# A change to a kernel

A Trainium2 kernel in raw Bass. Each change is traced through the code before it is run; then its result is given, and at the end why.

## The inputs

From the reference program:

~~~python
D_MODEL = 1024
BATCH = 1
SEQ = 256
DEPTH = 2
DEC_BATCH = 8
DEC_SEQ = 1
PAST_LEN = 1024
PAGE_SIZE = 128
N_MIXERS = 2
N_CONV_LAYERS = (DEPTH + 1) // 2
N_ATTN_LAYERS = DEPTH // 2
PLE_DIM = 256
EPS = 1e-6
D_CONV = D_MODEL
CONV_WIDTH = 31
N_HEADS = 16
QK_NOPE_DIM = 64
QK_ROPE_DIM = 32
V_HEAD_DIM = 64
Q_LORA = 384
KV_LORA = 256
ROPE_THETA = 10000.0
ATTN_SCALE = 1.0 / math.sqrt(QK_NOPE_DIM + QK_ROPE_DIM)
Q_BLOCK = 128
N_GROUPS = 4
EXPERTS_PER_GROUP = 8
N_EXPERTS = N_GROUPS * EXPERTS_PER_GROUP
TOP_K = 2
D_EXPERT = 256
kernel_name = "hybrid_conv_mla_hmoe_decode_step"
~~~

The reference program's inputs, by name, type and shape:

~~~text
x_prompt: float32 [1, 256, 1024]
x_sample: float32 [8, 1, 1024]
p_prompt: float32 [2, 1, 256, 256]
p_sample: float32 [2, 8, 1, 256]
state_conv: float32 [1, 8, 30, 1024]
cache_ckv: float32 [80, 1, 128, 256]
cache_kpe: float32 [80, 1, 128, 32]
page_table: int32 [8, 8]
norm_mix: float32 [2, 1024]
norm_ffn: float32 [2, 1024]
norm_final: float32 [1024]
conv_w_pw1: float32 [1, 1024, 2048]
conv_b_pw1: float32 [1, 2048]
conv_w_dw: float32 [1, 31, 1024]
conv_b_dw: float32 [1, 1024]
conv_ln_g: float32 [1, 1024]
conv_ln_b: float32 [1, 1024]
conv_w_pw2: float32 [1, 1024, 1024]
mla_w_dq: float32 [1, 1024, 384]
mla_g_q: float32 [1, 384]
mla_w_uq: float32 [1, 384, 1536]
mla_w_dkv: float32 [1, 1024, 288]
mla_g_kv: float32 [1, 256]
mla_w_uk: float32 [1, 256, 16, 64]
mla_w_uv: float32 [1, 256, 16, 64]
mla_w_o: float32 [1, 1024, 1024]
moe_w_group: float32 [2, 1024, 4]
moe_b_group: float32 [2, 4]
moe_w_expert: float32 [2, 1024, 32]
moe_b_expert: float32 [2, 32]
moe_w_gate: float32 [2, 32, 1024, 256]
moe_w_up: float32 [2, 32, 1024, 256]
moe_w_down: float32 [2, 32, 256, 1024]
ple_w_in: float32 [2, 256, 1024]
ple_g: float32 [2, 1024]
ple_w_gate: float32 [2, 1024, 1024]
~~~

## The kernel

This version passes the check below. Parts that the changes do not touch are left out, as marked.

~~~python
from contextlib import ExitStack
import numpy as np
import concourse.bass as bass
from concourse import mybir
F32 = mybir.dt.float32
I32 = mybir.dt.int32
U32 = mybir.dt.uint32
ALU = mybir.AluOpType
ACT = mybir.ActivationFunctionType
AX = mybir.AxisListType
P = 128
D = 1024
KD = D // P
TP, TS = 256, 8
T = TP + TS
TILES = [(0, 128), (128, 128), (256, TS)]
EPS = 1e-6
CW = 31
# ... lines 19 to 34 left out
SB = 4
# ... lines 36 to 40 left out
NSLOT = 9
ARENA = 21840
C_ID, C_ONE, C_TRI, C_ROT, C_COS, C_SIN = 0, 128, 256, 384, 512, 512 + T
C_MASK = C_SIN + T
C_IOTA = C_MASK + 384
C_GRP = C_IOTA + NPAIR
C_XW = C_GRP + E
# ... lines 48 to 63 stand in the diff
G_DQ = G_PLE0 + 5
G_DKV, G_UQ, G_UK, G_UV, G_WO = G_DQ + 2, G_DQ + 4, G_DQ + 7, G_DQ + 8, G_DQ + 9
G_MOE1 = G_WO + 4
G_PLE1 = G_MOE1 + 3 * E
NPIECE = G_PLE1 + 5
G_MOE, G_PLE = [G_MOE0, G_MOE1], [G_PLE0, G_PLE1]
ASIDE = [(E - 2, 2), (E - 1, 2), (E - 1, 0), (E - 1, 1)]
SKIPPED = [G_MOE[l] + 3 * e + c for l in range(2) for e, c in ASIDE]
def arrivals(g):
    return 16 * (g // NSLOT + 1 - sum(x % NSLOT == g % NSLOT and x < g for x in SKIPPED))
# ... lines 74 to 76 left out
for _name, _c in [("n0", 8), ("ln", 8), ("n1", 8), ("n2", 8), ("n3", 8), ("q", KQ), ("kv", KK), ("n4", 8), ("n5", 8),
                  ("n6", 8)]:
    NORMS.append(_name if _name != 'ln' else 'lnv')
    SQ[_name] = _n
    _n += _c
def constants():
    c = np.zeros((P, C_ALL), np.float32)
    i = np.arange(P)
    c[:, C_ID:C_ID + P] = np.eye(P)
# ... lines 86 to 92 left out
    pos = np.concatenate([np.arange(TP), np.full(TS, PAST)]).astype(np.float32)
    freq = np.power(np.float32(10000.0), -np.arange(DR // 2, dtype=np.float32) / np.float32(DR // 2))
    ang = (pos[None, :] * freq[i % (DR // 2)][:, None]).astype(np.float32)
    c[:, C_COS:C_COS + T] = np.cos(ang)
    c[:, C_SIN:C_SIN + T] = np.sin(ang)
    later = np.where(i[None, :] > i[:, None], NEG, 0)
    c[:, C_MASK:C_MASK + P] = later
    c[:, C_MASK + 2 * P:C_MASK + 3 * P] = later
    c[:, C_IOTA:C_IOTA + NPAIR] = np.arange(NPAIR)
# ... lines 102 to 108 stand in the diff
    NPOOL = a["cache_ckv"].shape[0]
    with ExitStack() as ctx:
        def sb(name, shape, dt=F32):
            return ctx.enter_context(nc.sbuf_tensor(name, shape, dt))
        def sem(name):
            return ctx.enter_context(nc.semaphore(name))
        ring = sb("ring", [P, NSLOT, SLOT])
        cst = sb("cst", [P, C_ALL])
        hT = sb("hT", [P, KD, T])
        xn_sq = sb("xn_sq", [P, 2, KD, T])
        xnT, sq = xn_sq[:, 0], xn_sq[:, 1]
# ... lines 120 to 125 stand in the diff
        pages = sb("pages", [1, TS * PAGES], I32)
        arena = sb("arena", [P, ARENA])
        bank = [ctx.enter_context(nc.psum_tensor(f"bank{i}", [P, 512], F32)) for i in range(8)]
        def place(at, *shape):
            n = int(np.prod(shape))
            v = arena[:, at:at + n]
            if len(shape) == 2:
                v = v.rearrange("p (a b) -> p a b", a=shape[0])
# ... lines 134 to 147 stand in the diff
        R, _ = place(0, 3, 2, D)
        XGT, q = place(3 * SLOT, KD, XCOLS)
        q_xe = q
        xe, q = place(q, 3, KD, W)
# ... lines 152 to 154 left out
        orow, q = place(q, 3, D // 2)
# ... lines 156 to 158 left out
        assert q <= ARENA
        rt = {}
        for name, n in (("L", G + E), ("gl8", 8), ("gmx", 8), ("em", E), ("G32", E), ("emx", 8), ("M1", E), ("M2", E),
                        ("M", E), ("pos", E), ("ex", 5), ("eidx", 2), ("gidx", 1), ("gsum", 1), ("den", 1), ("ridx", 2), ("w1", 1),
                        ("w2", 1), ("slot1", 1), ("slot2", 1)):
            rt[name] = sb("rt_" + name, [P, 3, n])
        gix = sb("gix", [P, 3, 8], U32)
        eix = sb("eix", [P, 3, 8], U32)
        rcol = sb("rcol", [P, 3])
        cnt = sb("cnt", [P, E])
        incl = sb("incl", [P, E])
        off = sb("off", [P, E])
        most = sb("most", [P, 1])
        offI = sb("offI", [P, E], I32)
        mostI = sb("mostI", [P, 1], I32)
        xst = sb("xst", [P, NXW, E])
        xstI = sb("xstI", [P, NXW, E], I32)
        idx = [sb(f"idx{i}", [P, 3, 2], U32) for i in range(2)]
# ... lines 177 to 201 left out
        pnew, q2 = place(q2, TS)
        assert q2 <= q3
        q = q3
        PTn = wdw[0:TS, 0:P]
# ... lines 206 to 211 left out
        assert q2 <= b2
# ... lines 213 to 215 left out
        assert q <= ARENA, q
        page1 = xn_sq[:].rearrange("p a b c -> p (a b c)")[:, 0:PAGES * 2 * KL].rearrange("p (g f) -> p g f", g=PAGES)
        CKX = [page0, page1] + [ring[:, i:i + 2, :].rearrange("p a b -> p (a b)").rearrange("p (g f) -> p g f", g=PAGES)
                                for i in (G_UQ % NSLOT, G_UQ % NSLOT + 2)]
        CKT = [x[:, :, KL:2 * KL].rearrange("p g (k t) -> p g k t", k=KK) for x in CKX]
        ident = cst[:, C_ID:C_ID + P]
        ones = cst[:, C_ONE:C_ONE + P]
        tri = cst[:, C_TRI:C_TRI + P]
        full = [sem(f"bank_full{i}") for i in range(8)]
        free = [sem(f"bank_free{i}") for i in range(8)]
        w_in = [sem(f"w_in{i}") for i in range(NSLOT)]
# ... lines 227 to 232 stand in the diff
        s_xn = sem("xn_chunks")
        s_rs = sem("roots")
        s_inv = sem("inverse_roots")
# ... lines 236 to 250 stand in the diff
        s_hot = sem("pair_masks")
        s_w = sem("pair_gates")
        s_slot = sem("pair_slots")
        s_S = sem("selection")
# ... lines 255 to 271 left out
        x_w, x_xe, x_gu, x_sg, x_hid, x_tr, x_ht, x_dn, x_out, x_row = (
            [sem(f"x{i}_{n}") for i in range(2)] for n in
# ... lines 274 to 277 left out
        s_ckin = [sem(f"cache{i}") for i in range(SB)]
# ... lines 279 to 283 left out
        taken, used, turn = {}, [0] * 8, [0]
        def open_bank(pe, key):
            b = turn[0] % 8
            turn[0] += 1
            taken[key] = (b, used[b])
            if used[b]:
                pe.wait_ge(free[b], used[b])
            used[b] += 1
            return bank[b]
        def is_full(key):
            return full[taken[key][0]]
        def arrive(eng, key):
            b, u = taken[key]
            eng.wait_ge(full[b], u + 1)
            return bank[b]
        def is_free(key):
            return free[taken[key][0]]
        def freed(eng, key):
            b, u = taken[key]
            eng.wait_ge(free[b], u + 1)
        def slot(g):
            return ring[:, g % NSLOT, :]
        def landed(eng, g):
            eng.wait_ge(w_in[g % NSLOT], arrivals(g))
        def experts(eng, body):
            for j in range(3):
                body(0, j)
            with eng.Fori(1, E // 3) as it:
# ... lines 312 to 315 left out
        def gu_slots(l, it, j):
            if isinstance(it, int) and 3 * it + j == E - 1:
                return aside_gu
            g = (G_MOE[l] + 3 * j) % NSLOT
            return ring[:, g:g + 2, :]
        def stored(layers, j):
            return 32 * layers * len(range(j, E, 3))
        erow = erows.rearrange("(e w) (c d) -> e w c d", e=E, c=2)
# ... lines 324 to 329 stand in the diff
        @block.tensor
        def _(pe):
            pe.wait_ge(s_cst, 16)
            def sum_squares(key, src, n, base):
                ps = open_bank(pe, key)
                for k in range(n):
                    pe.wait_ge(s_sq, base + k + 1)
                    t = mm(ps[:, 0:T], ones, src[:, k, :], start=(k == 0), stop=(k == n - 1))
                t.then_inc(is_full(key), 1)
            def chunk(key, n, lhs, rhs, cols=T, wait=None):
                ps = open_bank(pe, key)
                for k in range(n):
                    if wait:
                        wait(k)
# ... lines 344 to 350 stand in the diff
                    landed(pe, g)
                    def wait(k):
                        if c == 0 and kind == 0:
# ... lines 354 to 364 stand in the diff
                w = slot(g).rearrange("p (k f) -> p k f", k=KD)
                landed(pe, g)
                chunk(("pw2", m), KD, lambda k: w[:, k, (m % 2) * P:(m % 2 + 1) * P], lambda k: zT[:, k, :],
                      wait=(lambda k: pe.wait_ge(s_zs, k + 1)) if m == 0 else None)
            sum_squares("n1", sq, KD, SQ["n1"])
            def moe(l, norm):
                ps = open_bank(pe, ("router", l))
                pe.wait_ge(s_wr, 32)
                for i, (t0, n) in enumerate(TILES):
                    for k in range(KD):
                        if i == 0:
                            pe.wait_ge(s_xn, KD * norm + k + 1)
                        t = mm(ps[0:n, i * (G + E):(i + 1) * (G + E)], xnT[:, k, t0:t0 + n], wr[:, l, k, :],
                               start=(k == 0), stop=(k == KD - 1))
                t.then_inc(is_full(("router", l)), 1)
                for i, (t0, n) in enumerate(TILES):
                    for hf in range(2):
                        ps = open_bank(pe, ("row", l, i, hf))
                        for k in range(4):
                            t = tr(ps[0:n, k * P:(k + 1) * P], xnT[:, 4 * hf + k, t0:t0 + n], ident)
                        t.then_inc(is_full(("row", l, i, hf)), 1)
                ps = open_bank(pe, ("inv", l))
                pe.wait_ge(s_inv, NORMS.index("n1" if l == 0 else "n4") + 1)
                for i, (t0, n) in enumerate(TILES):
                    t = mm(ps[0:n, i:i + 1], rstd[0:1, t0:t0 + n], ones[0:1, 0:1], start=True, stop=True)
                t.then_inc(is_full(("inv", l)), 1)
                ps = open_bank(pe, ("rank", l))
                pe.wait_ge(s_hot, l + 1)
                M = rt["M"]
                for i, (t0, n) in enumerate(TILES):
                    for b in range(i + 1):
                        m = TILES[b][1]
                        mm(ps[0:n, i * E:(i + 1) * E], (tri if b == i else ones)[0:m, 0:n], M[0:m, b, :],
# ... lines 398 to 401 left out
                t.then_inc(is_full(("rank", l)), 1)
# ... lines 403 to 405 left out
                for hf in range(2):
                    for k in range(KD):
# ... lines 408 to 413 left out
                        t.then_inc(is_full(("xg", l, hf, k)), 1)
# ... lines 415 to 436 left out
                def first_half(it, j):
# ... lines 438 to 443 left out
                    else:
                        for c in range(2):
                            pe.wait_ge(w_in[(G_MOE[l] + 3 * j + c) % NSLOT], piece_turn(l, it, j, c))
                    gate_up(bank[j], xe[:, j, :, :], gu_slots(l, it, j), range(KD // 2))
                def second_half(it, j):
                    gate_up(bank[j], xe[:, j, :, :], gu_slots(l, it, j), range(KD // 2, KD)).then_inc(s_gu, 1)
                def body(it, j):
# ... lines 451 to 465 left out
                    else:
                        pe.wait_ge(w_in[(G_MOE[l] + 3 * j + 2) % NSLOT], piece_turn(l, it, j, 2))
                        w = slot(G_MOE[l] + 3 * j + 2)
                    down(bank[4 + j], hidT[:, j, :], w).then_inc(s_dn, 1)
# ... lines 470 to 479 left out
                with pe.If(pe.value_load(mostI[0:1, 0:1], min_val=0, max_val=NPAIR) > CAP):
                    for m in range(KD):
                        freed(pe, ("pin", l, m))
                    with pe.Fori(0, E) as e:
                        for i in range(NXW):
                            pe.wait_ge(x_w[l], 48 * e + 48)
                            pe.wait_ge(x_xe[l], NXW * e + (i + 1))
                            gate_up(bank[0], xe[:, 0, :, :], exw[:, 0:2, :], range(KD)).then_inc(x_gu[l], 1)
# ... lines 488 to 490 left out
                            down(bank[4], hidT[:, 0, :], exw[:, 2, :]).then_inc(x_dn[l], 1)
                ps = [open_bank(pe, ("mo", l, k)) for k in range(KD)]
                for i, (t0, n) in enumerate(TILES):
                    pe.wait_ge(s_mix, 3 * l + i + 1)
                    for k in range(KD):
                        t = tr(ps[k][:, t0:t0 + n], R[0:n, i, 0, k * P:(k + 1) * P], ident[0:n, 0:n])
                        if i == 2:
                            t.then_inc(is_full(("mo", l, k)), 1)
            def embed(l, norm):
                for m in range(KD):
# ... lines 501 to 503 left out
                    chunk(("pg", l, m), KD, lambda k: w[:, k, (m % 2) * P:(m % 2 + 1) * P], lambda k: xnT[:, k, :],
                          wait=(lambda k: pe.wait_ge(s_xn, KD * norm + k + 1)) if m == 0 else None)
# ... lines 506 to 515 left out
            for m in range(KQ):
                chunk(("cq", m), KD, lambda k: dq(k)[:, m * P:(m + 1) * P], lambda k: xnT[:, k, :],
                      wait=(lambda k: pe.wait_ge(s_xn, KD * 3 + k + 1)) if m == 0 else None)
# ... lines 519 to 528 left out
            for c in range(4):
                chunk(("qp", c), KQ, lambda k: uq[k][:, H * DN + c * P:H * DN + (c + 1) * P], lambda k: cqT[:, k, :],
                      wait=(lambda k: pe.wait_ge(s_cq, k + 1)) if c == 0 else None)
# ... lines 532 to 540 left out
            for c in range(KD):
                chunk(("kn", c), KK, lambda k: uk[:, k, c * P:(c + 1) * P], lambda k: ckvT[:, k, 0:TP], cols=TP,
                      wait=(lambda k: pe.wait_ge(s_ck, k + 1)) if c == 0 else None)
# ... lines 544 to 550 left out
            t.then_inc(is_full("ckr"), 1)
# ... lines 552 to 554 left out
            for odd in range(2):
# ... lines 556 to 561 left out
                t.then_inc(is_full(("ql", odd)), 1)
            def scores(h):
# ... lines 564 to 575 left out
                t.then_inc(is_full(("sc", h)), 1)
            def turn_weights(h):
# ... lines 578 to 581 left out
                t.then_inc(is_full(("pt", h)), 1)
            def values(h):
# ... lines 584 to 596 left out
                if h % 2:
                    t.then_inc(is_full(("o", c)), 1)
            def sample_scores(B):
                if B == 0:
                    freed(pe, ("ql", 0))
                    freed(pe, ("ql", 1))
                    pe.wait_ge(s_qps, 4 * SB)
                for i in range(SB):
                    pe.wait_ge(s_ckin[i], 16 * PAGES * (B + 1))
                pe.wait_ge(s_kpin, 16 * PAGES * SB * (B + 1))
                for q2 in range(3):
# ... lines 608 to 618 left out
                    t.then_inc(is_full(("ss", B, q2)), 1)
            def sample_weights(B):
                pe.wait_ge(t_pe, B + 1)
                for hf in range(2):
# ... lines 623 to 625 left out
                    t.then_inc(is_full(("sp", B, hf)), 1)
                ps = open_bank(pe, ("sn", B))
                pe.wait_ge(t_pn, B + 1)
                tr(ps[0:TS, 0:P], pnew, ident).then_inc(is_full(("sn", B)), 1)
            def sample_values(B):
# ... lines 631 to 638 left out
                mm(ps[:, 0:KL], PTn, ckR[0:TS, :], start=False, stop=True).then_inc(is_full(("sv", B)), 1)
            def sample_out(B):
# ... lines 641 to 644 left out
                t.then_inc(is_full(("st", B)), 1)
# ... lines 646 to 666 left out
            t.then_inc(is_full("so"), 1)
# ... lines 668 to 681 left out
        def vcol(name, k):
            return vt[:, VCOL[name] + k:VCOL[name] + k + 1]
        @block.vector
        def _(dve):
# ... lines 686 to 690 left out
            def inverse_root(key, n):
                ps = arrive(dve, key)
                v.tensor_scalar(rstd[:], ps[:, 0:T], 1.0 / n, EPS, ALU.mult, ALU.add).then_inc(is_free(key), 1)
                dve.wait_ge(s_rs, NORMS.index(key) + 1)
                v.reciprocal(rstd[:], rstd[:]).then_inc(s_inv, 1)
                dve.wait_ge(s_inv, NORMS.index(key) + 1)
            def norm(key, gain, col):
                inverse_root(key, D)
                for k in range(KD):
                    v.scalar_tensor_tensor(out=xnT[:, k, :], in0=hT[:, k, :], scalar=vcol(gain, col + k), in1=rstd[:],
                                           op0=ALU.mult, op1=ALU.mult).then_inc(s_xn, 1)
            def gained(gain, col, k):
                v.tensor_scalar(xnT[:, k, :], hT[:, k, :], vcol(gain, col + k), None, ALU.mult).then_inc(s_xn, 1)
            def add_to_h(key, k):
                ps = arrive(dve, key)
                v.tensor_tensor(hT[:, k, :], hT[:, k, :], ps[:, 0:T], ALU.add).then_inc(is_free(key), 1)
            def add_and_gain(group, gain, col):
                for k in range(KD + 1):
                    if k < KD:
                        add_to_h(group + (k,), k)
                    if k:
                        freed(dve, group + (k - 1,))
                        gained(gain, col, k - 1)
            dve.wait_ge(s_x, 16)
            dve.wait_ge(s_vec, 16)
            norm("n0", "norm_mix", 0)
# ... lines 717 to 724 stand in the diff
                ps = arrive(dve, key)
                freed(dve, ("pw1", 1, c))
                v.scalar_tensor_tensor(out=uT[:, c, CW - 1:CW - 1 + TP], in0=ps[:, 0:TP], scalar=vcol("conv_b_pw1", c),
                                       in1=sgu[:, c % 4, 0:TP], op0=ALU.add, op1=ALU.mult)
                v.scalar_tensor_tensor(out=stT[:, c, :, CW - 1], in0=ps[:, TP:T], scalar=vcol("conv_b_pw1", c),
                                       in1=sgu[:, c % 4, TP:T], op0=ALU.add, op1=ALU.mult)\
                 .then_inc(is_free(key), 1)
            def sample_taps(c):
# ... lines 733 to 769 stand in the diff
            dve.wait_ge(s_z, KD)
            for k in range(KD):
                v.tensor_tensor(zT[:, k, :], zT[:, k, :], mu, ALU.subtract).then_inc(s_zc, 1)
            inverse_root("lnv", D)
            for k in range(KD):
                v.tensor_tensor(zT[:, k, :], zT[:, k, :], rstd[:], ALU.mult).then_inc(s_zn, 1)
            add_and_gain(("pw2",), "norm_ffn", 0)
            inverse_root("n1", D)
            def route(l):
                L, gl8, gmx, em, G32, emx, M1, M2, M, pos, ex, eidx, gidx, gsum, den, ridx, w1, w2, slot1, slot2 = (
                    rt[n] for n in ("L", "gl8", "gmx", "em", "G32", "emx", "M1", "M2", "M", "pos", "ex", "eidx", "gidx",
                                    "gsum", "den", "ridx", "w1", "w2", "slot1", "slot2"))
                iota = cst[:, C_IOTA:C_IOTA + NPAIR]
                n3 = G + E
# ... lines 784 to 790 stand in the diff
                dve.wait_ge(s_col, l + 1)
                freed(dve, ("inv", l))
                for i, (t0, n) in enumerate(TILES):
                    t = v.scalar_tensor_tensor(out=L[0:n, i, :], in0=ps[0:n, i * n3:(i + 1) * n3],
                                               scalar=rcol[0:n, i:i + 1], in1=br[0:n, l, :], op0=ALU.mult, op1=ALU.add)
                t.then_inc(is_free(key), 1)
# ... lines 797 to 805 left out
                step(v.tensor_tensor(G32[:], cst[:, C_GRP:C_GRP + E].unsqueeze(1).to_broadcast([P, 3, E]),
                                     gidx[:].to_broadcast([P, 3, E]), ALU.is_equal))
                step(v.tensor_tensor(em[:], L[:, :, G:n3], G32[:], ALU.mult))
                step(v.tensor_scalar(pos[:], G32[:], BIG, -BIG, ALU.mult, ALU.add))
                step(v.tensor_tensor(em[:], em[:], pos[:], ALU.add))
# ... lines 811 to 817 left out
                io = cst[:, C_IOTA:C_IOTA + E].unsqueeze(1).to_broadcast([P, 3, E])
                v.tensor_tensor(M1[:], io, eidx[:, :, 0:1].to_broadcast([P, 3, E]), ALU.is_equal)
                step(v.tensor_tensor(M2[:], io, eidx[:, :, 1:2].to_broadcast([P, 3, E]), ALU.is_equal))
                v.tensor_tensor(M[:], M1[:], M2[:], ALU.add).then_inc(s_hot, 1)
                v.tensor_tensor(ex[:, :, 0:G], gl8[:, :, 0:G], gmx[:, :, 0:1].to_broadcast([P, 3, G]), ALU.subtract)
# ... lines 823 to 830 left out
                v.tensor_tensor(pos[0:TS, 2, :], ps[0:TS, 2 * E:3 * E], off[0:TS, :], ALU.add)\
                 .then_inc(is_free(key), 1)
# ... lines 833 to 838 left out
                for i, (t0, n) in enumerate(TILES):
                    step(v.tensor_scalar(S[0:n, i, :], iota[0:n, :], slot1[0:n, i, :], None, ALU.is_equal))
                    v.scalar_tensor_tensor(out=S[0:n, i, :], in0=iota[0:n, :], scalar=slot2[0:n, i, :],
                                           in1=S[0:n, i, :], op0=ALU.is_equal, op1=ALU.add).then_inc(s_S, 1)
# ... lines 843 to 868 left out
            def moe(l):
                route(l)
                for hf in range(2):
                    for k in range(1, KD, 2):
                        key = ("xg", l, hf, k)
                        ps = arrive(dve, key)
                        v.tensor_copy(XGT[:, k, hf * HALF:(hf + 1) * HALF], ps[:, 0:HALF]).then_inc(is_free(key), 1)
# ... lines 876 to 904 left out
                for m in range(KD):
                    key = ("pin", l, m)
                    ps = arrive(dve, key)
                    v.tensor_copy(pinT[:, m, :], ps[:, 0:T]).then_inc(is_free(key), 1)
# ... lines 909 to 920 left out
                for i, (t0, n) in enumerate(TILES):
                    dve.wait_ge(s_gat[i], 32 * (l + 1))
                    dve.wait_ge(s_g1, 3 * l + i + 1)
                    v.scalar_tensor_tensor(out=R[0:n, i, 0, :], in0=R[0:n, i, 1, :], scalar=rt["w2"][0:n, i, :],
                                           in1=R[0:n, i, 0, :], op0=ALU.mult, op1=ALU.add).then_inc(s_mix, 1)
                add_and_gain(("mo", l), "ple_g", KD * l)
            def embed(l):
                for m in range(KD + 1):
                    if m < KD:
                        key = ("pg", l, m)
                        ps = arrive(dve, key)
                        v.tensor_tensor(sgp[:, m % 2, :], ps[:, 0:T], rstd[:], ALU.mult).then_inc(is_free(key), 1)
# ... lines 933 to 946 left out
            for m in range(KQ):
                ps = arrive(dve, ("cq", m))
                v.tensor_tensor(cqr[:, m, :], ps[:, 0:T], rstd[:], ALU.mult).then_inc(is_free(("cq", m)), 1)
            for m in range(KK):
                ps = arrive(dve, ("kv", m))
                v.tensor_tensor(kvr[:, m, :], ps[:, 0:T], rstd[:], ALU.mult).then_inc(is_free(("kv", m)), 1)
            ps = arrive(dve, "kpe")
            v.tensor_tensor(kr, ps[:, 0:T], rstd[:], ALU.mult).then_inc(is_free("kpe"), 1)
# ... lines 955 to 969 left out
            def rotate(key, raw, out, done):
                ps = arrive(dve, key)
                step(v.tensor_tensor(rtmp[:, 0, :], raw, cos, ALU.mult))
                v.tensor_tensor(rtmp[:, 1, :], ps[:, 0:T], sin, ALU.mult).then_inc(is_free(key), 1)
                freed(dve, key)
                v.tensor_tensor(out, rtmp[:, 0, :], rtmp[:, 1, :], ALU.add).then_inc(done, 1)
# ... lines 976 to 982 left out
            for c in range(KD):
                ps = arrive(dve, ("kn", c))
                v.tensor_copy(knT[:, c, :], ps[:, 0:TP]).then_inc(is_free(("kn", c)), 1)
# ... lines 986 to 991 left out
            for odd in range(2):
                key = ("ql", odd)
                ps = arrive(dve, key)
                v.tensor_copy(qlat[:, :, :, odd:H:2].rearrange("p k b c -> p k c b"),
                              ps[:, 0:KK * KD * TS].rearrange("p (k c b) -> p k c b", k=KK, c=KD))\
                 .then_inc(is_free(key), 1)
# ... lines 998 to 1000 left out
            def head_max(h):
# ... lines 1002 to 1005 left out
                v.scalar_tensor_tensor(out=sS[:, h % 2, :], in0=ps[:, 0:384], scalar=SCALE,
                                       in1=cst[:, C_MASK:C_MASK + 384], op0=ALU.mult, op1=ALU.add)\
                 .then_inc(is_free(key), 1)
# ... lines 1009 to 1018 left out
            def head_out(c):
                ps = arrive(dve, ("o", c))
                v.tensor_copy(oT[:, c, 0:TP], ps[:, 0:TP]).then_inc(is_free(("o", c)), 1)
# ... lines 1022 to 1037 left out
            def sample_turned(B):
                for hf in range(2):
                    key = ("sp", B, hf)
                    ps = arrive(dve, key)
                    v.tensor_copy(PTs[:, 4 * hf:4 * hf + 4, :], ps[:, :].rearrange("p (g h) -> p g h", g=4))\
                     .then_inc(is_free(key), 1)
                key = ("sn", B)
                ps = arrive(dve, key)
                v.tensor_scalar(PTn, ps[0:TS, 0:P], cst[0:TS, C_BAT + B:C_BAT + B + 1], None, ALU.mult)\
                 .then_inc(is_free(key), 1)
            def sample_rows(B):
# ... lines 1049 to 1054 left out
                t.then_inc(is_free(("sv", B)), 1)
            def sample_latent(B):
                ps = arrive(dve, ("st", B))
                src = ps[:, 0:KK * P].rearrange("p (k i h) -> p k h i", k=KK, i=SB)
                for k in range(KK):
                    t = v.tensor_copy(olat[:, k, :, SB * B:SB * (B + 1)], src[:, k, 0:H, :])
                t.then_inc(is_free(("st", B)), 1)
            for i in range(H + 2):
# ... lines 1063 to 1070 left out
                if i - 1 in SAMPLE_AT:
                    (sample_max, sample_turned, sample_rows, sample_latent)[SAMPLE_AT.index(i - 1)](0)
# ... lines 1073 to 1081 left out
            v.tensor_copy(oT[:, :, TP:T], ps[:, 0:KD * TS].rearrange("p (c b) -> p c b", c=KD))\
             .then_inc(is_free("so"), 1)
            add_and_gain(("wo",), "norm_ffn", KD)
            inverse_root("n4", D)
            dve.wait_ge(s_done, 32 + 64)
            moe(1)
            inverse_root("n5", D)
            embed(1)
            norm("n6", "norm_final", 0)
        @block.scalar
# ... lines 1092 to 1103 stand in the diff
                    s.activation(sq[:, at + k, :], src[:, k, :], ACT.Square).then_inc(s_sq, 1)
            def root(key):
                freed(act, key)
                s.activation(rstd[:], rstd[:], ACT.Sqrt).then_inc(s_rs, 1)
            def h_ready(key):
                return lambda k: freed(act, key + (k,))
# ... lines 1110 to 1122 stand in the diff
                act.wait_ge(s_zn, k + 1)
                s.activation(zT[:, k, :], zT[:, k, :], ACT.Silu, bias=vcol("conv_ln_b", k),
                             scale=vcol("conv_ln_g", k)).then_inc(s_zs, 1)
            squares("n1", hT, KD, h_ready(("pw2",)))
            root("n1")
            def moe(l):
                ex = rt["ex"]
                for i, (t0, n) in enumerate(TILES):
                    for hf in range(2):
# ... lines 1132 to 1136 left out
                        s.mul(XR[0:n, i, hf * 512:(hf + 1) * 512], ps[0:n, :], rcol[0:n, i:i + 1])\
                         .then_inc(is_free(key), 1)
                act.wait_ge(s_pre, l + 1)
                s.activation(ex[:], ex[:], ACT.Exp).then_inc(s_ex, 1)
                for hf in range(2):
                    for k in range(0, KD, 2):
                        key = ("xg", l, hf, k)
                        ps = arrive(act, key)
                        s.copy(XGT[:, k, hf * HALF:(hf + 1) * HALF], ps[:, 0:HALF]).then_inc(is_free(key), 1)
                act.wait_ge(s_off, l + 1)
                eb = E * l
                def window_out(it, j):
# ... lines 1149 to 1152 left out
                    s.copy(orow[:, j, :], bank[4 + j][:, :]).then_inc(s_out, 1)
# ... lines 1154 to 1157 left out
                def body(it, j):
# ... lines 1159 to 1162 left out
                    s.activation(sg[:, j, :], bank[j][:, 0:P], ACT.Silu).then_inc(s_sg, 1)
# ... lines 1164 to 1170 left out
                with act.If(act.value_load(mostI[0:1, 0:1], min_val=0, max_val=NPAIR) > CAP):
# ... lines 1172 to 1174 left out
                    with act.Fori(0, E) as e:
                        for i in range(NXW):
                            act.wait_ge(x_gu[l], NXW * e + (i + 1))
                            s.activation(sg[:, 0, :], bank[0][:, 0:P], ACT.Silu).then_inc(x_sg[l], 1)
                            act.wait_ge(x_dn[l], NXW * e + (i + 1))
                            s.copy(orow[:, 0, :], bank[4][:, :]).then_inc(x_out[l], 1)
# ... lines 1181 to 1203 left out
            for c in range(4):
                ps = arrive(act, ("qp", c))
                s.copy(qpr[:, c, :], ps[:, 0:T]).then_inc(is_free(("qp", c)), 1)
            for m in range(KD):
                ps = arrive(act, ("qn", m))
                s.copy(qnT[:, m, :], ps[:, 0:T]).then_inc(is_free(("qn", m)), 1)
            for i in range(2):
                for hf in range(2):
                    ps = arrive(act, ("V", i, hf))
                    s.copy(V[:, i, hf * 512:(hf + 1) * 512], ps[:, :]).then_inc(is_free(("V", i, hf)), 1)
            ps = arrive(act, "ckr")
            s.copy(ckR[0:TS, :], ps[0:TS, 0:KL]).then_inc(is_free("ckr"), 1)
# ... lines 1216 to 1225 left out
            def head_weights(h):
# ... lines 1227 to 1229 left out
                s.copy(PT[:, h % 3, :], ps[:, 0:384]).then_inc(is_free(("pt", h)), 1)
            def sample_exp(B):
                act.wait_ge(t_ng, B + 1)
                if B:
                    arrive(act, ("sp", B - 1, 1))
                    arrive(act, ("sn", B - 1))
                for q2 in range(3):
                    n = 512 if q2 < 2 else 1
                    ps = bank[taken[("ss", B, q2)][0]]
                    s.activation(pp[:, 512 * q2:512 * q2 + n], ps[:, 0:n], ACT.Exp, bias=sstat[:, B, 3:4], scale=SCALE,
                                 accum_out=sstat[:, B, 4 + q2:5 + q2]).then_inc(is_free(("ss", B, q2)), 1)
# ... lines 1241 to 1261 left out
                return w.rearrange("o (p k) f -> p (o k f)", k=KD)
            return w.rearrange("o (k p) f -> p (o k) f", k=FK)
        @block.gpsimd
        def _(pool):
# ... lines 1266 to 1295 stand in the diff
            made = [0]
            def step(ins):
                made[0] += 1
                ins.then_inc(s_pl, 1)
                pool.wait_ge(s_pl, made[0])
            def moe(l):
# ... lines 1302 to 1304 left out
                def gather(rows, at):
                    for i, (t0, n) in enumerate(TILES):
# ... lines 1307 to 1348 left out
            pool.dma_start(out["ckv_p"], ckvT[:, :, 0:TP]).then_inc(s_done, 16)
            pool.dma_start(out["ckv_s"], ckvT[:, :, TP:T]).then_inc(s_done, 16)
            pool.wait_ge(s_kpe, 1)
            pool.dma_start(out["kpe_p"], kpeT[0:DR, 0:TP]).then_inc(s_done, 16)
            pool.dma_start(out["kpe_s"], kpeT[0:DR, TP:T]).then_inc(s_done, 16)
# ... lines 1354 to 1357 left out
        def _(sp):
# ... lines 1359 to 1375 left out
            def used_up(g):
# ... lines 1377 to 1381 left out
                if g in last:
                    b, u = taken[last[g]]
                    sp.wait_ge(full[b], u + 1)
                else:
                    l = int(g >= G_MOE1)
                    e, c = divmod(g - G_MOE[l], 3)
                    sp.wait_ge(s_gu if c < 2 else s_dn, E * l + e + 1)
            def fill(g):
                used_up(g)
                at = g - (3 * E if g > G_MOE0 else 0) - (3 * E if g > G_MOE1 else 0)
                sp.dma_start(slot(g), a["stream"][at]).then_inc(w_in[g % NSLOT], 16)
            def page_numbers(b):
                return [sp.value_load(pages[0:1, b * PAGES + n:b * PAGES + n + 1], min_val=0, max_val=NPOOL - 1)
                        for n in range(PAGES)]
            def load_cache(b, pg):
                if b >= SB:
                    arrive(sp, ("sv", b // SB - 1))
                elif b >= 2:
                    arrive(sp, (("qn", KD - 1), ("kn", KD - 1))[b - 2])
                for n in range(PAGES):
                    sp.dma_start(CKX[b % SB][:, n, :], a["cache_ckv"][bass.ds(pg[n], 1)].rearrange("o p f -> p (o f)"))\
                        .then_inc(s_ckin[b % SB], 16)
            def expert(l, it, j):
                e = 3 * it + j
                for c in range(3):
# ... lines 1407 to 1409 left out
                    if isinstance(it, int):
                        used_up(g + NSLOT * it)
                    else:
                        sp.wait_ge(s_gu if c < 2 else s_dn, e + (E * l - 2))
                    d = slot(g) if c < 2 else slot(g).rearrange("p (k f) -> p k f", k=FK)
                    sp.dma_start(d, expert_weights(l, e, c)).then_inc(w_in[g % NSLOT], 16)
            def expert_stream(l):
                for j in range(3):
                    expert(l, 0, j)
                arrive(sp, ("inv", l))
                for e, c in ASIDE:
                    d = aside_gu[:, c, :] if c < 2 else aside_down[:, e - (E - 2), :].rearrange("p (k f) -> p k f",
                                                                                              k=FK)
                    sp.dma_start(d, expert_weights(l, e, c)).then_inc(s_aside, 16)
                with sp.Fori(1, E // 3) as it:
                    for j in range(3):
                        expert(l, it, j)
# ... lines 1427 to 1434 stand in the diff
            for i in range(3):
                sp.wait_ge(s_gat[i], 32)
            for g in range(G_PLE0 + 2, G_MOE1):
                fill(g)
            sp.wait_ge(s_pg, 16)
            arrive(sp, "kpe")
            arrive(sp, "kv")
            for B in range(TS // SB):
                numbers = [page_numbers(SB * B + i) for i in range(SB)]
                for i in range(SB):
                    load_cache(SB * B + i, numbers[i])
            expert_stream(1)
            fill(G_PLE1)
            fill(G_PLE1 + 1)
            for i in range(3):
                sp.wait_ge(s_gat[i], 64)
            for g in range(G_PLE1 + 2, NPIECE):
                fill(g)
            for k in (0, KD // 2):
                sp.wait_ge(s_xn, 6 * KD + k + KD // 2)
                sp.dma_start(out["y"][:, k:k + KD // 2], xnT[:, k:k + KD // 2, :]).then_inc(s_y, 16)
            sp.wait_ge(s_y, 32)
            sp.wait_ge(s_done, 16 * 6)
def packed(x):
    def chunks(w):
        w = w.reshape(-1, P, *w.shape[1:])
        return np.swapaxes(w, 0, 1)
    def piece(w):
        w = chunks(w).reshape(P, -1)
        return np.concatenate([w, np.zeros((P, SLOT - w.shape[1]), w.dtype)], 1)
    b = {}
    b["xT"] = chunks(np.concatenate([x["x_prompt"][0], x["x_sample"][:, 0]], 0).T)
    p = np.concatenate([x["p_prompt"][:, 0], x["p_sample"][:, :, 0]], 1)
# ... lines 1468 to 1473 stand in the diff
    b["w_router"] = np.swapaxes(np.stack([chunks(wr[l]) for l in range(2)]), 0, 1)
    br = np.concatenate([x["moe_b_group"], x["moe_b_expert"]], 1)
    b["b_router"] = np.broadcast_to(br[None], (P, 2, G + E))
    b["page_table"] = x["page_table"].reshape(1, -1)
    ckv = x["cache_ckv"][:, 0]
    ckvT = np.swapaxes(np.swapaxes(ckv, 1, 2).reshape(-1, KK, P, PAGE), 1, 2).reshape(-1, P, KK * PAGE)
    b["cache_ckv"] = np.concatenate([ckv, ckvT], 2)
    b["cache_kpeT"] = np.swapaxes(x["cache_kpe"][:, 0], 1, 2)
    b["ukT"] = chunks(np.transpose(x["mla_w_uk"][0], (1, 2, 0)).reshape(H * DN, KL))
    s = []
    for i in range(4):
        for kind in range(2):
            s.append(x["conv_w_pw1"][0][:, (4 * kind + i) * 256:(4 * kind + i + 1) * 256])
# ... lines 1487 to 1492 left out
    dkv = np.concatenate([dkv[:, 0:KL]] + [dkv[:, KL:]] * (P // DR), 1)
    s += [dkv[512 * i:512 * (i + 1)] for i in range(2)]
    uq = x["mla_w_uq"][0].reshape(QL, H, DN + DR)
    uq = np.concatenate([uq[:, :, 0:DN].reshape(QL, -1), uq[:, :, DN:].reshape(QL, -1)], 1)
    s += [uq[P * k:P * (k + 1)] for k in range(KQ)]
    s += [x["mla_w_uk"][0].reshape(KL, H * DN), x["mla_w_uv"][0].reshape(KL, H * DV)]
# ... lines 1499 to 1503 left out
    b["constants"] = constants()
# ... lines 1505 to 1526 left out
~~~

## The check

Each version is built for the chip and then run in the instruction-level simulator with its race detector on. The run must end, and the outputs must be finite and agree with the reference within bounds. A version can fail by a data race, a semaphore race, a deadlock, NaN or inf, wrong values, a read of memory that it has not written, or a refusal by the build. The simulator fills memory that was never written with NaN and refuses most reads of bytes that still belong to an earlier tile. The race detector takes semaphore waits and drains, with what follows from them, as order. Queue order serves between TensorE's matmuls and transposes, except in the row-tile case below; on another engine it does not order a compute instruction's write after an earlier compute instruction's read, whatever the distance. It also counts as data races, when nothing orders them, two engines on one PSUM bank and 32-partition quadrant, reads included; two matmuls from different row tiles of one tiling mode into one bank and quadrant; and two Pool instructions in which different Q7 cores both read or both write the same 16 partitions, the cores being counted from each operand's start partition. A wait on an engine's compute instruction covers its earlier compute instructions. Most reads of SBUF or PSUM bytes last written under another tensor's name are refused, padding included.

## Change 1, to the kernel above

~~~diff
--- before.py
+++ after.py
@@ -48,16 +48,19 @@
 C_BASE = C_XW + NXW * E
 C_NEW = C_BASE + 2 * E
 C_BAT = C_NEW + TS
-C_ALL = C_BAT + TS // SB
+C_EYE = C_BAT + TS // SB
+C_ALL = C_EYE + 32
 VEC = [("norm_mix", 2 * KD), ("norm_ffn", 2 * KD), ("ple_g", 2 * KD), ("norm_final", KD), ("conv_ln_g", KD),
        ("conv_ln_b", KD), ("conv_b_dw", KD), ("conv_b_pw1", 2 * KD), ("mla_g_q", KQ), ("mla_g_kv", KK)]
 VCOL, NVEC = {}, 0
 for _name, _n in VEC:
     VCOL[_name] = NVEC
     NVEC += _n
-CONV_DVE, CONV_POOL, CONV_PE = [(0, 1, 2), (4, 5)], 3, [6, 7]
-Z_ORDER = [0, 1, 2, 4, 5, 3, 6, 7]
-GLU_AT = [6, 12, 18, 24, 30]
+NQ, CG = 4, 32
+TQ = (CW + NQ - 1) // NQ
+UW = 288
+SW = (TQ - 1) * NQ + TP
+PAIRS = KD // 2
 SAMPLE_AT = [2, 4, 6, 8]
 G_PW1, G_PW2, G_MOE0 = 0, 8, 12
 G_PLE0 = G_MOE0 + 3 * E
@@ -102,7 +105,8 @@
     c[:, C_GRP:C_GRP + E] = np.arange(E) // EG
     c[:, C_XW:C_BASE] = np.repeat(CAP * np.arange(1, NXW + 1), E)
     c[:, C_NEW:C_BAT] = np.arange(TS) % SB == i[:, None] // HP
-    c[:, C_BAT:] = np.arange(TS // SB) == i[:, None] // SB
+    c[:, C_BAT:C_EYE] = np.arange(TS // SB) == i[:, None] // SB
+    c[:, C_EYE:] = np.arange(CG) == i[:, None] % CG
     c[:, C_BASE:C_NEW] = np.concatenate([CAP * np.arange(E), XROWS * np.arange(E)])
     return c
 def build(nc, a, out, erows, xrows):
@@ -120,6 +124,7 @@
         pT = sb("pT", [P, 2, 2, T])
         vt = sb("vt", [P, NVEC])
         wdw = sb("wdw", [P, CW * KD])
+        wq = sb("wq", [P, KD * NQ * TQ])
         wr = sb("wr", [P, 2, KD, G + E])
         br = sb("br", [P, 2, G + E])
         rstd = sb("rstd", [P, T])
@@ -134,14 +139,18 @@
             elif len(shape) == 3:
                 v = v.rearrange("p (a b c) -> p a b c", a=shape[0], b=shape[1])
             return v, at + n
-        uT, q = place(0, KD, CW - 1 + TP)
+        uT, q = place(0, KD, UW)
         zT, q = place(q, KD, T)
         stT, q = place(q, KD, TS, CW)
         sgu, q = place(q, 4, T)
         ctmp, q = place(q, TS, CW)
         mu, q = place(q, T)
-        dg, q = place(q, len(CONV_PE), CW, P)
-        tapped, q = place(q, 2, TP)
+        dg, q = place(q, KD, NQ * TQ, CG)
+        shifted = []
+        for _ in range(2):
+            u4, q = place(q, NQ, 2, SW)
+            shifted.append(u4)
+        assert q <= ARENA, q
         XR, q = place(0, 3, D)
         S, q = place(q, 3, NPAIR)
         exw, _ = place(0, 3, SLOT)
@@ -227,6 +236,7 @@
         s_cst, s_x, s_vec, s_dw, s_st, s_p, s_wr, s_pg = (sem("in_" + n) for n in
                                                          ("cst", "x", "vec", "dw", "st", "p", "wr", "pages"))
         s_tab = sem("in_tables")
+        s_wq = sem("in_taps_by_block")
         s_uk = sem("in_ukT")
         s_aside = sem("w_aside")
         s_sq = sem("squares")
@@ -236,15 +246,13 @@
         s_col = sem("inverse_roots_turned")
         s_dve = sem("dve_steps")
         s_pl = sem("pool_steps")
-        s_cv = sem("conv_steps")
         s_z = sem("conv_chunks")
         s_zc = sem("centred_chunks")
         s_zn = sem("normed_chunks")
         s_zs = sem("silu_chunks")
         s_zero = sem("pads_zeroed")
         s_dg = sem("tap_diagonals")
-        s_zm = sem("pool_products")
-        s_zp = sem("pool_taps")
+        s_u4 = [sem(f"shifted{i}") for i in range(2)]
         s_pad = sem("window_pad_zeroed")
         s_ex = sem("router_exp")
         s_pre = sem("router_diffs")
@@ -324,6 +332,16 @@
         xrow = xrows.rearrange("(e x w) (c d) -> e x w c d", e=E, x=NXW + 1, c=2)
         def piece_turn(l, it, j, c):
             return 16 * it + arrivals(G_MOE[l] + 3 * j + c)
+        def shift_blocks(eng, p, blocks):
+            freed(eng, ("pw1", 0, 2 * p + 1))
+            if p == 0:
+                eng.wait_ge(s_zero, 2)
+            if p >= 2:
+                arrive(eng, ("taps", 2 * (p - 2) + 1))
+            for b in blocks:
+                for r in range(NQ):
+                    eng.dma_start(shifted[p % 2][CG * r:CG * (r + 1), b],
+                                  uT[CG * b:CG * (b + 1), 2 * p:2 * p + 2, r:r + SW]).then_inc(s_u4[p % 2], 16)
         block = ctx.enter_context(nc.Block())
         mm = nc.tensor.matmul
         tr = nc.tensor.transpose
@@ -344,7 +362,7 @@
                     t = mm(ps[:, 0:cols], lhs(k), rhs(k), start=(k == 0), stop=(k == n - 1))
                 t.then_inc(is_full(key), 1)
             sum_squares("n0", sq, KD, SQ["n0"])
-            for c in range(KD):
+            def expand(c):
                 for kind in range(2):
                     g = G_PW1 + 2 * (c // 2) + kind
                     w = slot(g).rearrange("p (k f) -> p k f", k=KD)
@@ -354,11 +372,31 @@
                             pe.wait_ge(s_xn, k + 1)
                     chunk(("pw1", kind, c), KD, lambda k: w[:, k, (c % 2) * P:(c % 2 + 1) * P],
                           lambda k: xnT[:, k, :], wait=wait)
-            for i, c in enumerate(CONV_PE):
-                freed(pe, ("pw1", 0, c))
-                chunk(("taps", c), CW, lambda j: dg[:, i, j, :], lambda j: uT[:, c, j:j + TP], cols=TP,
-                      wait=lambda j: pe.wait_ge(s_dg, CW * i + j + 1))
-            chunk("lnm", KD, lambda k: ones, lambda k: zT[:, Z_ORDER[k], :], wait=lambda k: pe.wait_ge(s_z, k + 1))
+            def taps(p):
+                pe.wait_ge(s_u4[p % 2], 16 * NQ * NQ * (p // 2 + 1))
+                for c in (2 * p, 2 * p + 1):
+                    ps = open_bank(pe, ("taps", c))
+                    pe.wait_ge(s_dg, c + 1)
+                    for q in range(TQ):
+                        for b in range(NQ):
+                            t = mm(ps[CG * b:CG * (b + 1), 0:TP], dg[:, c, TQ * b + q, :],
+                                   shifted[p % 2][:, b, c % 2, NQ * q:NQ * q + TP], start=(q == 0), stop=(q == TQ - 1))
+                    t.then_inc(is_full(("taps", c)), 1)
+            def means(ks):
+                ps = bank[taken["lnm"][0]]
+                for k in ks:
+                    pe.wait_ge(s_z, k + 1)
+                    t = mm(ps[:, 0:T], ones, zT[:, k, :], start=(k == 0), stop=(k == KD - 1))
+                return t
+            for p in range(PAIRS):
+                expand(2 * p)
+                expand(2 * p + 1)
+                if p:
+                    taps(p - 1)
+            open_bank(pe, "lnm")
+            means(range(KD // 2))
+            taps(PAIRS - 1)
+            means(range(KD // 2, KD)).then_inc(is_full("lnm"), 1)
             sum_squares("lnv", sq, KD, SQ["ln"])
             for m in range(KD):
                 g = G_PW2 + m // 2
@@ -717,8 +755,7 @@
             dve.wait_ge(s_dw, 16)
             dve.wait_ge(s_tab, 16)
             dve.wait_ge(s_st, 16)
-            dve.wait_ge(s_zero, 1)
-            cv = 0
+            dve.wait_ge(s_zero, 2)
             tap = wdw[:].rearrange("p (j k) -> p k j", k=KD)
             def glu(c):
                 key = ("pw1", 0, c)
@@ -733,37 +770,22 @@
                 step(v.tensor_tensor(ctmp, stT[:, c, :, :], tap[:, c, :].unsqueeze(1).to_broadcast([P, TS, CW]),
                                      ALU.mult))
                 step(v.reduce_sum(zT[:, c, TP:T], ctmp, AX.X))
-                v.tensor_scalar(zT[:, c, TP:T], zT[:, c, TP:T], vcol("conv_b_dw", c), None, ALU.add)\
-                 .then_inc(s_z, 1)
-            for c in CONV_DVE[0]:
-                glu(c)
-            for group in CONV_DVE:
-                for c in group:
+                v.tensor_scalar(zT[:, c, TP:T], zT[:, c, TP:T], vcol("conv_b_dw", c), None, ALU.add)
+            def prompt_taps(c):
+                ps = arrive(dve, ("taps", c))
+                v.tensor_scalar(zT[:, c, 0:TP], ps[:, 0:TP], vcol("conv_b_dw", c), None, ALU.add)\
+                 .then_inc(s_z, 1).then_inc(is_free(("taps", c)), 1)
+            for p in range(PAIRS):
+                for c in (2 * p, 2 * p + 1):
+                    glu(c)
+                for c in (2 * p, 2 * p + 1):
                     freed(dve, ("pw1", 0, c))
-                    v.tensor_scalar(zT[:, c, 0:TP], uT[:, c, 0:TP], wdw[:, c:c + 1], vcol("conv_b_dw", c), ALU.mult,
-                                    ALU.add).then_inc(s_cv, 1)
-                    cv += 1
-                for j in range(1, CW):
-                    if group is CONV_DVE[0] and j in GLU_AT:
-                        glu(len(group) + GLU_AT.index(j))
-                    for c in group:
-                        dve.wait_ge(s_cv, cv - len(group) + 1)
-                        v.scalar_tensor_tensor(out=zT[:, c, 0:TP], in0=uT[:, c, j:j + TP],
-                                               scalar=wdw[:, j * KD + c:j * KD + c + 1], in1=zT[:, c, 0:TP],
-                                               op0=ALU.mult, op1=ALU.add).then_inc(s_cv, 1)
-                        cv += 1
-                for c in group:
-                    dve.wait_ge(s_cv, cv)
                     sample_taps(c)
-            dve.wait_ge(s_zp, CW)
-            sample_taps(CONV_POOL)
-            for c in CONV_PE:
-                freed(dve, ("pw1", 0, c))
-                key = ("taps", c)
-                ps = arrive(dve, key)
-                v.tensor_scalar(zT[:, c, 0:TP], ps[:, 0:TP], vcol("conv_b_dw", c), None, ALU.add)\
-                 .then_inc(is_free(key), 1)
-                sample_taps(c)
+                if p:
+                    prompt_taps(2 * p - 2)
+                    prompt_taps(2 * p - 1)
+            prompt_taps(KD - 2)
+            prompt_taps(KD - 1)
             ps = arrive(dve, "lnm")
             v.tensor_scalar(mu, ps[:, 0:T], 1.0 / D, None, ALU.mult).then_inc(is_free("lnm"), 1)
             freed(dve, "lnm")
@@ -784,7 +806,7 @@
                 key = ("router", l)
                 ps = arrive(dve, key)
                 dve.wait_ge(s_wr, 32)
-                dve.wait_ge(s_zero, 4)
+                dve.wait_ge(s_zero, 5)
                 inv = arrive(dve, ("inv", l))
                 v.tensor_copy(rcol[:, 0:2], inv[:, 0:2]).then_inc(s_col, 1)
                 v.tensor_copy(rcol[0:TS, 2:3], inv[0:TS, 2:3]).then_inc(is_free(("inv", l)), 1)
@@ -1092,12 +1114,13 @@
         def _(act):
             act.dma_start(cst[:, 0:C_COS], a["constants"][:, 0:C_COS]).then_inc(s_cst, 16)
             act.dma_start(vt[:], a["vectors"]).then_inc(s_vec, 16)
+            act.dma_start(wq[:], a["tapsQ"]).then_inc(s_wq, 16)
+            act.dma_start(cst[:, C_COS:C_ALL], a["constants"][:, C_COS:C_ALL]).then_inc(s_tab, 16)
             act.dma_start(wdw[:], a["tapsT"]).then_inc(s_dw, 16)
             act.dma_start(stT, a["stateT"]).then_inc(s_st, 16)
             act.dma_start(pT[:], a["pT"]).then_inc(s_p, 16)
             act.dma_start(wr[:], a["w_router"]).then_inc(s_wr, 16)
             act.dma_start(br[:], a["b_router"]).then_inc(s_wr, 16)
-            act.dma_start(cst[:, C_COS:C_ALL], a["constants"][:, C_COS:C_ALL]).then_inc(s_tab, 16)
             def squares(name, src, n, ready, at=0):
                 for k in range(n):
                     ready(k)
@@ -1110,13 +1133,18 @@
             squares("n0", hT, KD, lambda k: act.wait_ge(s_x, 16))
             root("n0")
             act.wait_ge(s_vec, 16)
+            def shift(p):
+                shift_blocks(act, p, range(NQ // 2, NQ))
             for c in range(KD):
+                if c and c % 2 == 0:
+                    shift(c // 2 - 1)
                 key = ("pw1", 1, c)
                 ps = arrive(act, key)
                 if c >= 4:
                     freed(act, ("pw1", 0, c - 4))
                 s.activation(sgu[:, c % 4, :], ps[:, 0:T], ACT.Sigmoid, bias=vcol("conv_b_pw1", KD + c))\
                  .then_inc(is_free(key), 1)
+            shift(PAIRS - 1)
             squares("ln", zT, KD, lambda k: act.wait_ge(s_zc, k + 1))
             root("lnv")
             for k in range(KD):
@@ -1266,30 +1294,16 @@
             g = nc.gpsimd
             pool.dma_start(pages[:], a["page_table"]).then_inc(s_pg, 16)
             g.memset(uT[:, :, 0:CW - 1], 0.0).then_inc(s_zero, 1)
+            g.memset(uT[:, :, CW - 1 + TP:UW], 0.0).then_inc(s_zero, 1)
             g.memset(rt["L"][:], 0.0).then_inc(s_zero, 1)
             g.memset(rt["pos"][:], 0.0).then_inc(s_zero, 1)
             g.memset(rt["gl8"][:], -BIG).then_inc(s_zero, 1)
-            pool.wait_ge(s_cst, 16)
-            pool.wait_ge(s_dw, 16)
-            for i, c in enumerate(CONV_PE):
-                for j in range(CW):
-                    g.tensor_scalar(dg[:, i, j, :], ident, wdw[:, j * KD + c:j * KD + c + 1], None, ALU.mult)\
-                     .then_inc(s_dg, 1)
-            c = CONV_POOL
-            freed(pool, ("pw1", 0, c))
-            g.tensor_scalar(zT[:, c, 0:TP], uT[:, c, 0:TP], wdw[:, c:c + 1], vcol("conv_b_dw", c), ALU.mult, ALU.add)\
-             .then_inc(s_zp, 1)
-            for j in range(1, CW + 1):
-                if j < CW:
-                    if j >= 3:
-                        pool.wait_ge(s_zp, j - 1)
-                    g.tensor_scalar(tapped[:, j % 2, :], uT[:, c, j:j + TP], wdw[:, j * KD + c:j * KD + c + 1], None,
-                                    ALU.mult).then_inc(s_zm, 1)
-                if j > 1:
-                    pool.wait_ge(s_zm, j - 1)
-                    pool.wait_ge(s_zp, j - 1)
-                    g.tensor_tensor(zT[:, c, 0:TP], zT[:, c, 0:TP], tapped[:, (j - 1) % 2, :], ALU.add)\
-                     .then_inc(s_zp, 1)
+            pool.wait_ge(s_tab, 16)
+            pool.wait_ge(s_wq, 16)
+            eye = cst[:, C_EYE:C_EYE + CG].unsqueeze(1).to_broadcast([P, NQ * TQ, CG])
+            for c in range(KD):
+                g.tensor_tensor(dg[:, c], wq[:, c * NQ * TQ:(c + 1) * NQ * TQ].unsqueeze(2)
+                                .to_broadcast([P, NQ * TQ, CG]), eye, ALU.mult).then_inc(s_dg, 1)
             freed(pool, ("pw1", 0, KD - 1))
             pool.dma_start(out["csp"], uT[:, :, TP:TP + CW - 1]).then_inc(s_done, 16)
             pool.dma_start(out["css"], stT).then_inc(s_done, 16)
@@ -1427,8 +1441,12 @@
                 for j in range(E % 3):
                     expert(l, E // 3, j)
             sp.dma_start(hT[:], a["xT"]).then_inc(s_x, 16)
-            for g in range(G_MOE0):
+            for g in range(NSLOT):
                 fill(g)
+            for p in range(PAIRS):
+                for g in range(NSLOT + 2 * p, min(NSLOT + 2 * p + 2, G_MOE0)):
+                    fill(g)
+                shift_blocks(sp, p, range(NQ // 2))
             expert_stream(0)
             fill(G_PLE0)
             fill(G_PLE0 + 1)
@@ -1468,6 +1486,9 @@
     b["pT"] = np.swapaxes(np.stack([chunks(p[l].T) for l in range(2)]), 0, 1)
     b["vectors"] = np.concatenate([x[n].reshape(-1, P) for n, _ in VEC], 0).T
     b["tapsT"] = x["conv_w_dw"].reshape(CW * KD, P).T
+    w = np.concatenate([x["conv_w_dw"][0], np.zeros((NQ * TQ - CW, D), np.float32)])
+    w = w.reshape(TQ, NQ, KD, P // CG, CG).transpose(1, 4, 2, 3, 0)
+    b["tapsQ"] = w.reshape(P, KD * NQ * TQ)
     st = np.transpose(x["state_conv"][0], (2, 0, 1))
     b["stateT"] = chunks(np.concatenate([st, np.zeros((D, TS, 1), st.dtype)], 2))
     wr = np.concatenate([x["moe_w_group"], x["moe_w_expert"]], 2)
~~~

### Trace

1. Hunks in order.
- Constants: `C_EYE` (32 columns), `NQ=4`, `CG=32`, `TQ=8`, `UW=288`, `SW=284`, `PAIRS=4`. The old conv split is dropped.
- `constants()`: fills `C_EYE`.
- Buffers: `wq`; the arena gets a wider `uT`, a new `dg` and two `shifted` buffers.
- Semaphores: adds `s_wq` and two `s_u4`; drops `s_cv`, `s_zm`, `s_zp`.
- `shift_blocks`: SBUF-to-SBUF DMAs from SP and ACT.
- TensorE: `expand`, `taps`, `means`.
- VectorE: all prompt taps come from PSUM; `s_zero` thresholds become 2 and 5.
- ACT: loads `wq`, moves the tables earlier, issues shifts.
- Pool: two pad memsets, eight `dg` products.
- SP: fills interleaved with shifts. Host: `tapsQ`.

2. Space. `uT` is 8·288=2304, `zT` ends at 4416, `stT` (8·8·31) at 6400, `sgu` at 7456, `ctmp` at 7704, `mu` at 7968. `dg` (8·32·32=8192) ends at 16160. Each `shifted` is 4·2·284=2272, so the end is 20704, under 21840. Outside the arena the growth is 1024+128 bytes per partition; the SBUF total cannot be formed. Semaphores: three added, three removed.

3. Does the block layout compute the convolution? Partition 32r+i of `shifted[..., b, ...]` holds channel 32b+i shifted by r. `tapsQ` has axes (q,r,c,b,i), transposed to (r,i,c,b,q), so `wq[32r+i, c, b, q]` is tap 4q+r of channel 128c+32b+i. `dg` multiplies it by `m == p % 32`. Output row 32b+m then sums w[4q+r]·u[t+4q+r] over all r and q. For q=7, r=3 the tap is 31, which the host pads with zero. The values are right.

4. Bounds and unwritten bytes. The source slice ends at r+SW=287 at most, inside 288. Columns 0:30 and 286:288 are memset, and `glu` writes 30:286. The matmul reads up to 4·7+256=284 columns, all written. The zero tap meets column 286, which is zeroed and therefore not NaN. The shift at p=0 waits `s_zero` 2, which is both pad memsets, and later shifts on that engine keep this order. The router wait rises to 5 for five memsets. `C_EYE` arrives under `s_tab` and `wq` under `s_wq`, and Pool waits for both.

5. Are four quadrants in one bank legal? Each `mm` has K=128, M=32 and output start 32b, so there are four column tiles and a single row tile. The Trainium skill's PSUM page says `first_mm` clears the bank only on the quadrants written. `start=(q == 0)` at b=1 therefore leaves b=0 intact. Matmuls complete in program order, so the increment on the last one covers all 32.

6. DMA counts. Per pair, SP issues 2·4 and ACT 2·4: 16 DMAs, 256 increments. PE waits 256, 256, 512, 512. Could p=2 increments satisfy the wait for p=0? They are issued after `arrive(eng, ("taps", 1))`, which follows PE's first wait. That arrival also orders the overwrite of `shifted[0]` after both of its readers. For p=3 the key is `("taps", 3)`, which does the same for `shifted[1]`. All sixteen DMAs are required, so partial completions cannot satisfy a wait.

7. Banks. n0 takes 0. Pair 0 takes 1–4, pair 1 takes 5,6,7,0, and taps 0,1 take 1,2. Pair 2 takes 3–6, and taps 2,3 take 7,0. Pair 3 takes 1–4, and taps 4,5 take 5,6. `lnm` takes 7, taps 6,7 take 0,1, and `lnv` takes 2. Bank 1 for pair 3 needs `prompt_taps(0)`, which VectorE runs in p=1. Bank 7 for `lnm` needs `prompt_taps(2)`, run in p=2. `lnm` stays open across taps 6,7, but those use other banks.

8. Deadlock on ACT? At c=2, shift 0 waits for `glu(1)`, whose sigmoid is already issued. At c=4 shift 1 waits for `glu(3)`. At c=6 shift 2 needs `glu(5)` and taps 1. VectorE reaches `glu(5)` after `prompt_taps(0)` and `(1)`, which need only shift 0. After c=7, shift 3 needs taps 3 and `glu(7)`. PE's taps 4,5 need shift 2, whose ACT half is issued before the sigmoid of c=6. `means(range(4))` needs `s_z` 4, given by taps 2,3. No cycle on this path.

9. Deadlock on SP? Pieces 0–8 fill first. Piece 9 reuses slot 0 and piece 10 slot 1, needing pair 0's consumers. Piece 11 needs pair 1's consumers, after shift 0. None of those `expand` calls waits for a later SP action. pw2 comes later, and the expert stream follows all shifts. The body of `last` is left out. The printed waits close this.

10. VectorE order. `sample_taps(c)` no longer increments `s_z`, but `prompt_taps(c)` follows it on the same engine, and a wait covers earlier instructions. PE reading `zT[:, c, TP:T]` is therefore covered. `ctmp` is rewritten only after the previous `reduce_sum` was awaited by `step`. The bias addition waits for that reduction too. `means` uses natural channel order, matching the order of `s_z`. The later subtraction waits `s_z` 8.

11. Two increments on one instruction: `.then_inc(s_z, 1).then_inc(is_free(("taps", c)), 1)`. Every other printed instruction carries at most one increment. Is this refused, or does the second replace the first? The Trainium skill does not say how many updates an instruction may carry. Each call adds an increment and returns something chainable. Nothing printed shows a limit, so this stays the open risk.

12. Pool. Each product takes SBUF operands, all starting at partition 0, so each core writes its own partitions. Removing the Pool waits on `s_cst` and `s_dw` leaves no printed early Pool read of `ident` or `wdw`. `dg` for channel c is awaited as `s_dg` c+1.

13. Reuse of the arena. `shifted` now occupies words 16160–20704, partly beyond the old conv layout. SP's aside loads wait for `("inv", 0)`, after every tap. The MoE pad memset (`s_pad`) lies in unprinted lines. The old `dg` also overlapped `XGT`, so no printed line makes this a new fault. `csp` still reads 256:286 after `glu(7)`.

14. Weighing. Layout, counts, banks, padding and reuse agree. The riskiest new access is the overwrite of `shifted[p % 2]`, closed by `arrive(eng, ("taps", 2 * (p - 2) + 1))`. The remaining doubts are the doubled increment, whose likely failure would be a build refusal, and the unformed SBUF total. A pass is the forecast.

Verdict before the run: it passes the check (chance of passing: 70 in 100).

### Result

The version was refused by the build.

~~~text
AssertionError: I-3110: 2 semaphore updates (conv_chunks, bank_free1) on one instruction; bass accepts 1. The compiler would reject bank_free1. Put bank_free1 on a later instruction.
  line 1539, in kernel: build(nc, a, out, erows, xrows)
  line 722, in build: @block.vector
  line 785, in _: prompt_taps(2 * p - 2)
  line 777, in prompt_taps: .then_inc(s_z, 1).then_inc(is_free(("taps", c)), 1)
~~~

## Trying a fix

Step 11 found it: `prompt_taps` puts `conv_chunks` and `bank_free1` on one instruction, two updates where 1 is accepted. Moving the sample columns' bias addition behind it gives `s_z` a later instruction; its wait covers both column ranges. No other printed line has the slip.

~~~diff
--- before.py
+++ after.py
@@ -771,9 +771,10 @@
                                      ALU.mult))
                 step(v.reduce_sum(zT[:, c, TP:T], ctmp, AX.X))
-                v.tensor_scalar(zT[:, c, TP:T], zT[:, c, TP:T], vcol("conv_b_dw", c), None, ALU.add)
             def prompt_taps(c):
                 ps = arrive(dve, ("taps", c))
                 v.tensor_scalar(zT[:, c, 0:TP], ps[:, 0:TP], vcol("conv_b_dw", c), None, ALU.add)\
-                 .then_inc(s_z, 1).then_inc(is_free(("taps", c)), 1)
+                 .then_inc(is_free(("taps", c)), 1)
+                v.tensor_scalar(zT[:, c, TP:T], zT[:, c, TP:T], vcol("conv_b_dw", c), None, ALU.add)\
+                 .then_inc(s_z, 1)
             for p in range(PAIRS):
                 for c in (2 * p, 2 * p + 1):
~~~

Each instruction now carries at most one increment, and `s_z` still reaches 8 in channel order. Every `prompt_taps(c)` follows `sample_taps(c)`, whose `step` awaited the sum, so the moved addition reads finished data. Allocation and the TensorE block were traced before the refusal, so the SBUF total was accepted. What remains is a fault in the ACT, Pool or SP blocks, or a race among the shift DMAs, that the refusal hid. Chance of passing: 84 in 100.

The patched version passed the check.

The run confirms that one update per instruction is accepted and that the moved increment serves both users of `s_z`; the patched version was not run on a chip. The patch cures the fault and keeps the whole change. It gives up the early bias addition of the sample columns, which now waits for the channel's tap bank. Swapping the two updates would not serve: `s_z` on the prompt's addition would leave the sample columns' addition behind it uncovered, and `means` reads those columns. The refusal had also hidden the rest of the VectorE block after the first `prompt_taps`, which the try did not list among what remained.

## Why change 1 failed

The builder accepts one semaphore update on a VectorE instruction such as this one; this rule comes from the message. Before the change the two updates sat apart: after a channel tapped on TensorE, the prompt's bias addition carried only `is_free(key)`, and the last instruction of `sample_taps(c)`, issued behind it, carried `s_z`. The change reversed that order and left the prompt's addition as the last instruction, so both updates met on it.

On a chip. The build refuses this version, so no program exists and nothing reaches a chip.

The trace in hindsight. Step 11 quoted the failing expression and noted that every other printed instruction carries at most one increment. It then stated without support that "Each call adds an increment and returns something chainable", and kept the matter as the open risk. A chainable call says nothing of how many updates the instruction holds. The question stayed open, yet step 14 made a pass the forecast, though it did name a build refusal as the likely form of failure.

The printed diff showed the signal: `s_z` moved off the end of `sample_taps` and onto an instruction that already had to free its bank.

A recount confirms the arena end of 20704, the 256 increments per pair and the bank order of step 7. Step 10's argument that a wait covers earlier instructions still holds, now with the roles turned: the sample addition carries `s_z`, and the prompt's addition is the earlier one. The patched version keeps the layout, the shifts and the Pool products, and it passes with them.

To carry over. When a change merges two signals onto one instruction, count the `then_inc` calls on it: this builder accepts one. If a later compute instruction on the same engine is already at hand, let it carry the second signal, since a wait on it covers the earlier compute instruction.
